# A change to a kernel

A Trainium2 kernel in Tile. Each change is traced through the code before it is run; then its result is given, and at the end why.

## The inputs

From the reference program:

~~~python
D_MODEL = 1024
BATCH = 1
SEQ = 256
DEPTH = 2
GRID_W = 64
CTX_LEN = 256
D_FF = 2816
N_MOD = 9
EPS = 1e-6
HY_C = 256
HY_GROUPS = 4
HY_ORDER = 2
HY_BANDS = 16
HY_EMB = 1 + 2 * HY_BANDS
HY_FFN = 64
HY_DECAY_TARGET = 1e-2
HY_FAST_PCT = 0.3
HY_SLOW_PCT = 1.5
HY_WINDOW_SHIFT = 0.05
SG_C = 256
SG_GROUPS = 4
SG_CHUNK = 128
MLA_HEADS = 8
MLA_NOPE = 64
MLA_ROPE = 32
MLA_V = 64
MLA_Q_RANK = 384
MLA_KV_RANK = 256
MLA_SCALE = (MLA_NOPE + MLA_ROPE) ** -0.5
ROPE_BASE = 10000.0
Q_BLOCK = 128
MIX_WIDTH = HY_C + SG_C + MLA_HEADS * MLA_V
OFF_SG = 3 * HY_C
OFF_Q = OFF_SG + 2 * SG_C
OFF_KV = OFF_Q + MLA_Q_RANK
OFF_KR = OFF_KV + MLA_KV_RANK
N_IN = OFF_KR + MLA_ROPE
kernel_name = "hybrid_hyena_sgu_mla_dit_trunk"
~~~

The reference program's inputs, by name, type and shape:

~~~text
x: float32 [1, 256, 1024]
c: float32 [1, 1024]
ctx: float32 [1, 256, 1024]
c_ctx: float32 [1024]
ada_w: float32 [2, 1024, 9216]
ada_b: float32 [2, 9216]
ffn1_wg: float32 [2, 1024, 2816]
ffn1_wu: float32 [2, 1024, 2816]
ffn1_wd: float32 [2, 2816, 1024]
w_in: float32 [2, 1024, 1952]
w_out: float32 [2, 1024, 1024]
hy_conv_w: float32 [2, 3, 768]
hy_conv_b: float32 [2, 768]
hy_w1: float32 [2, 33, 64]
hy_b1: float32 [2, 64]
hy_w2: float32 [2, 64, 64]
hy_b2: float32 [2, 64]
hy_w3: float32 [2, 64, 1024]
hy_freq: float32 [2, 2, 64]
hy_bias: float32 [2, 2, 256]
sg_ln_g: float32 [2, 256]
sg_ln_b: float32 [2, 256]
sg_w: float32 [2, 4, 128, 128]
sg_b: float32 [2, 4, 128]
mla_q_norm: float32 [2, 384]
mla_w_uq: float32 [2, 384, 768]
mla_kv_norm: float32 [2, 256]
mla_w_ukv: float32 [2, 256, 1024]
ffn2_wg: float32 [2, 1024, 2816]
ffn2_wu: float32 [2, 1024, 2816]
ffn2_wd: float32 [2, 2816, 1024]
final_norm: float32 [1024]
~~~

## The kernel

This version passes the check below. Parts that the changes do not touch are left out, as marked.

~~~python
import math
from contextlib import ExitStack
import numpy as np
import concourse.bass as bass
import concourse.tile as tile
from concourse import mybir
from concourse._compat import with_exitstack
F32 = mybir.dt.float32
F32R = mybir.dt.float32r
I32 = mybir.dt.int32
AF = mybir.ActivationFunctionType
ALU = mybir.AluOpType
AX = mybir.AxisListType
P = 128
D = 1024
KD = D // P
DEPTH = 2
# ... lines 18 to 24 left out
N_MOD = 9
# ... lines 26 to 38 left out
C_FW = C_ID + P
C_IV = C_FW + 512
C_TE = C_IV + 512
# ... lines 42 to 52 left out
F_END = F_KG + 2
# ... lines 54 to 72 left out
def tile_trunk(ctx: ExitStack, tc: tile.TileContext, xT, cT, ada_f, ada_w, w_up, w_dn, w_in, w_v, w_uq, w_ukv, w_out,
               cst, pp, fp, sgp, hyb, fnorm, out):
    nc = tc.nc
    V, A, G, PE = nc.vector, nc.scalar, nc.gpsimd, nc.tensor
    base = ctx.enter_context(tc.tile_pool(name="base", bufs=1))
    wp = ctx.enter_context(tc.tile_pool(name="wp", bufs=4))
    tp = ctx.enter_context(tc.tile_pool(name="tp", bufs=3))
    sm = ctx.enter_context(tc.tile_pool(name="sm", bufs=4))
    ps = ctx.enter_context(tc.tile_pool(name="ps", bufs=4, space=bass.MemoryType.PSUM))
    def bank(tag, bufs):
        return ps.tile([P, 512], F32, tag=tag, name=tag, bufs=bufs)
    def mm_bank():
        return bank("mm", 3)
    def dn_bank():
        return bank("dn", 2)
    def ms_bank():
        return bank("ms", 2)
    cw = base.tile([P, KD, 2], F32, name="cw")
    A.dma_start(out=cw, in_=cT)
    ppt = base.tile([P, DEPTH, F_END], F32, name="ppt")
    A.dma_start(out=ppt, in_=pp)
# ... lines 94 to 101 stand in the diff
    kre = base.tile([P, 2, 512], F32, name="kre")
    kim = base.tile([P, 2, 512], F32, name="kim")
    modv = [base.tile([P, N_MOD, 2, KD], F32, name=f"modv{l}") for l in range(DEPTH)]
    cc = base.tile([P, KD, 32], F32, name="cc")
    V.memset(cc, 0.0)
    pick = base.tile([P, 2, 32], F32, name="pick")
    V.memset(pick, 0.0)
# ... lines 109 to 124 stand in the diff
        raw = wp.tile([P, 1024], F32, tag="raw", name="raw", bufs=4)
# ... lines 126 to 141 stand in the diff
        t = sm.tile([P, 4], F32, tag="rt", name="rt")[:, :n]
        V.tensor_scalar(out=a, in0=srcs[0], scalar1=scale, scalar2=EPS, op0=ALU.mult, op1=ALU.add)
        for src in srcs[1:]:
            V.scalar_tensor_tensor(out=a, in0=src, scalar=scale, in1=a, op0=ALU.mult, op1=ALU.add)
        V.tensor_scalar(out=y.bitcast(I32), in0=a.bitcast(I32), scalar1=-0.5, scalar2=1597463007.0,
                        op0=ALU.mult, op1=ALU.add)
        for _ in range(3):
            V.scalar_tensor_tensor(out=t, in0=y, scalar=-0.5, in1=y, op0=ALU.mult, op1=ALU.mult)
# ... lines 150 to 158 stand in the diff
        return rsqrt([st[:, i * n:(i + 1) * n] for i in range(len(parts))], n, scale)
    def spread(col, n):
        bc = ms_bank()
        for j in range(n):
            PE.matmul(bc[:, j * P:(j + 1) * P], lhsT=col[:, j:j + 1].to_broadcast([P, P]), rhs=ident,
                      start=True, stop=True)
        return bc
    todo = [(l, m, k) for l in range(DEPTH) for m in (0, 1, 2, 3, 4, 7, 5, 6, 8) for k in range(KD)][2 * KD:]
    here, rows, sums = [], [], []
    def ada_load(tile_of):
        if todo:
            l, m, k = todo.pop(0)
            raw = tile_of()
            nc.sync.dma_start(out=raw, in_=ada_w[l, m, k])
            here.append((l, m, k, raw))
# ... lines 174 to 180 stand in the diff
                        V.tensor_scalar(out=sums[s], in0=raw, scalar1=cc[:, k, s:s + 1], scalar2=None, op0=ALU.mult)
                    else:
                        V.scalar_tensor_tensor(out=sums[s], in0=raw, scalar=cc[:, k, s:s + 1], in1=sums[s],
                                               op0=ALU.mult, op1=ALU.add)
            if k == KD - 1:
                p = bank("ad", 1)
                for s in range(2):
                    for q in range(4):
                        PE.matmul(p[32 * q:32 * q + 32, 0:256], lhsT=pick[:, s, :],
                                  rhs=sums[s][:, q * 256:(q + 1) * 256], start=(s == 0), stop=(s == 1))
                sums.clear()
                row = tp.tile([P, 256], F32, tag="arow", name="arow", bufs=2)
                A.copy(out=row, in_=p[:, :256])
                rows.append((l, m, row))
    def ada_flush():
        while rows:
            l, m, row = rows.pop(0)
            pt = ms_bank()
            for j in range(2):
                PE.transpose(pt[:, j * P:(j + 1) * P], row[:, j * P:(j + 1) * P], ident)
            src = pt[:, 0:256].rearrange("p (j q r) -> p j q r", j=2, q=4)
            for s in range(2):
                V.tensor_tensor(out=modv[l][:, m, s, :].rearrange("p (q j) -> p j q", j=2), in0=src[:, :, :, s],
# ... lines 204 to 224 stand in the diff
            for s in range(T // 256):
                c = slice(s * 256, (s + 1) * 256)
                A.activation(q[:, c], x[:, d, c], AF.Square)
            parts.append(q)
        else:
            sq = tp.tile([P, 512], F32, tag="t0", name="sq")
            A.activation(sq[:, :T], x[:, d, :T], AF.Square)
            eng.tensor_tensor(out=parts[0][:, :T], in0=parts[0][:, :T], in1=sq[:, :T], op=ALU.add)
    def norm(parts, T):
        with tc.manual_schedule(engines={DVE}):
            return spread(col_rstd(parts, T // P, 1.0 / D), T // P)
# ... lines 236 to 279 stand in the diff
            def step(k, which):
                c = slice(k * P, (k + 1) * P)
# ... lines 282 to 306 stand in the diff
        ps_ = [b() for b in banks]
        for (wh, wl), p, n in zip(ws, ps_, widths):
            for k in range(KD):
# ... lines 310 to 343 stand in the diff
            V.scalar_tensor_tensor(out=x[:, d, c], in0=psum[:, c], scalar=modv[l][:, m, s, d:d + 1], in1=x[:, d, c],
                                   op0=ALU.mult, op1=ALU.add)
    def ffn(l, f, T, h, nxt, steps, side=None):
        m0 = 6 * f
        with ExitStack() as es:
            fx = es.enter_context(tc.tile_pool(name=f"side{l}{f}", bufs=1, reuse_waits="tile"))
            fpool = es.enter_context(tc.tile_pool(name=f"ffn{l}{f}", bufs=1, reuse_waits="tile"))
            ah = fpool.tile([P, 8, 512], F32R, name="ah")
            al = fpool.tile([P, 8, 512], F32R, name="al")
            def tile_a():
                return fx.tile([P, 1024], F32, tag="araw", name="araw", bufs=3)
            def tile_s():
                return fx.tile([P, 1024], F32, tag="asum", name="asum", bufs=2)
# ... lines 357 to 402 stand in the diff
                ada_flush()
                for _ in range(min(n, left[0])):
                    while ahead[0] > 0 and len(here) < 3:
                        ada_load(tile_a)
# ... lines 407 to 413 stand in the diff
                        pass
                for i, m in enumerate(range(f0, f1)):
# ... lines 416 to 422 stand in the diff
                    V.tensor_tensor(out=a[:, :T], in0=sg[:, :T], in1=got[m, 1][:, :T], op=ALU.mult)
                    split(ah[:, i, :T], al[:, i, :T], a[:, :T])
# ... lines 425 to 430 stand in the diff
                n = f1 - f0
                for d in range(KD):
                    wh, wl = load_w(w_dn[l, f, d, :, f0 * P:f1 * P], n * P)
                    p = dn_bank()
                    for i in range(n):
                        c = slice(i * P, (i + 1) * P)
                        mm3(p[:, :T], (wh[:, c], wl[:, c]), (ah[:, i, :T], al[:, i, :T]), i == 0, i == n - 1)
                    slot(0 if end else 1)
                    residual(l, m0 + 2, d, T, p)
                    if end and h is not None:
                        if d == 0:
                            h.shifts()
                        h.ahead(d)
                    elif end:
                        squares(d, T, parts)
            assert left[0] == 0
            return h or parts
    def sine(o, p, b, f, a, n):
        V.tensor_scalar(out=a, in0=p, scalar1=b, scalar2=f, op0=ALU.add, op1=ALU.mult)
        V.tensor_scalar(out=n, in0=a, scalar1=1.0 / (2.0 * math.pi), scalar2=ROUND, op0=ALU.mult, op1=ALU.add)
        V.tensor_scalar(out=n, in0=n, scalar1=ROUND, scalar2=None, op0=ALU.subtract)
        for c in (TWO_PI_1, TWO_PI_2, TWO_PI_3):
            V.scalar_tensor_tensor(out=a, in0=n, scalar=-c, in1=a, op0=ALU.mult, op1=ALU.add)
        V.tensor_scalar(out=a, in0=a, scalar1=PI_IN, scalar2=-PI_IN, op0=ALU.min, op1=ALU.max)
        A.activation(o, a, AF.Sin)
    def filters(l, tile_of):
        small, w3, kt, work = tile_of(), tile_of(), tile_of(), tile_of()
        A.dma_start(out=small[0:64, 0:256], in_=cst[0:64, C_Z:C_END])
        A.dma_start(out=small[0:64, 256:256 + G_W3], in_=fp[l, :, 0:G_W3])
        A.dma_start(out=w3[0:64], in_=fp[l, :, G_W3:G_END])
        A.dma_start(out=kt, in_=cst[:, C_KT:C_Z])
        A.dma_start(out=work[0:1, 512:1024], in_=hyb[l])
# ... lines 463 to 477 left out
        hs = tile_of().rearrange("p (t c) -> p t c", t=2)
# ... lines 479 to 492 left out
        V.tensor_tensor(out=hs[0:1, 0, :], in0=hs[0:1, 0, :], in1=work[0:1, 512:1024], op=ALU.add)
        for dst, src, off, up in ((kre, hs, 0, 0), (kim, hd, 2 * P, 1)):
# ... lines 495 to 499 left out
            odd = tp.tile([P, 512], F32, tag="t0", name="odd")
            A.copy(out=odd, in_=pk[1])
            V.tensor_tensor(out=dst[:, 0, :], in0=odd, in1=pk[0], op=ALU.add)
            if up == 0:
                V.tensor_tensor(out=dst[:, 1, :], in0=pk[0], in1=odd, op=ALU.subtract)
            else:
                V.tensor_tensor(out=dst[:, 1, :], in0=odd, in1=pk[0], op=ALU.subtract)
            yield
    def mixing(l, mod, nxt):
        last = l == DEPTH - 1
        S = 1 if last else 2
        T = 256 * S
        NT = T // P
        with ExitStack() as es:
            pm = es.enter_context(tc.tile_pool(name=f"mix{l}", bufs=1, reuse_waits="tile"))
            z = pm.tile([P, 6, 512], F32, name="z")
            gu = pm.tile([P, 2, 512], F32, name="gu")
            ya = pm.tile([P, 4, 512], F32, name="ya")
            y = [z[:, 4], z[:, 5], gu[:, 0], gu[:, 1]] + [ya[:, i] for i in range(4)]
            qctx = ExitStack()
            pq = qctx.enter_context(tc.tile_pool(name=f"mixq{l}", bufs=1, reuse_waits="tile"))
            qh = pq.tile([P, 3, 512], F32R, name="qh")
            ql = pq.tile([P, 3, 512], F32R, name="ql")
            kh = pq.tile([P, 2, 512], F32R, name="kh")
            kl = pq.tile([P, 2, 512], F32R, name="kl")
            kr = pq.tile([P, 512], F32, name="kr")
            qt_ = pq.tile([P, C_KR - C_TE], F32, name="qt")
            tab = pq.tile([P, C_TE - C_FW], F32, name="tab")
            rkc = pq.tile([P, 4], F32, name="rkc")
            rqc = pq.tile([P, 4], F32, name="rqc")
            fwd = tab[:, 0:512].rearrange("p (e f) -> p e f", e=2)
            inv = tab[:, 512:1024].rearrange("p (e f n) -> p e f n", e=2, f=2)
            qtab = (qt_[:, 0:512], qt_[:, 512:1024])
# ... lines 533 to 539 stand in the diff
            rope = ph.tile([P, 2, 2, ROPE], F32, name="rope")
            def proj(i, n):
                return products([w_in[l, i]], [mm_bank], [n], hh, hl)[0]
            def gained(p, n, hi, lo, g, sq, first):
                A.activation(hi, p[:, :n], AF.Copy, scale=g)
                V.scalar_tensor_tensor(out=lo, in0=p[:, :n], scalar=g, in1=hi, op0=ALU.mult, op1=ALU.subtract)
                if first:
                    A.activation(sq[:, :n], p[:, :n], AF.Square)
                else:
                    t = tp.tile([P, 512], F32, tag="t0", name="gsq")
                    A.activation(t[:, :n], p[:, :n], AF.Square)
                    G.tensor_tensor(out=sq[:, :n], in0=sq[:, :n], in1=t[:, :n], op=ALU.add)
            first = mod.first([w_in[l, i] for i in range(3)], (512, 512, T))
            A.dma_start(out=rope, in_=cst[:, C_KR:C_KT].rearrange("p (b x r) -> p b x r", b=2, x=2))
            A.dma_start(out=sg, in_=sgp[l])
            A.dma_start(out=qt_, in_=cst[:, C_TE:C_KR])
            A.dma_start(out=tab, in_=cst[:, C_FW:C_TE])
            ksq = tp.tile([P, 512], F32, tag="ss0", name="ksq", bufs=1)
            for i in range(2):
                gained(first[i], 512, kh[:, i], kl[:, i], par[:, F_KG + i:F_KG + i + 1], ksq, i == 0)
            qsq = tp.tile([P, 512], F32, tag="ss7", name="qsq", bufs=1)
            for i in range(3):
                p = first[2] if i == 0 else proj(2 + i, T)
                gained(p, T, qh[:, i, :T], ql[:, i, :T], par[:, F_QG + i:F_QG + i + 1], qsq, i == 0)
            rk = col_rstd([ksq], 4, 1.0 / KV_RANK)
            V.tensor_copy(out=rkc, in_=rk)
            wv = [load_w(w_v[l, :, c0 * 288:c1 * 288], (c1 - c0) * 288) for c0, c1 in V_CUTS]
            mv = sm.tile([P, 4, 2], F32, tag="mv", name="mv")
            for tt in range(4):
                p = mm_bank()
# ... lines 570 to 581 left out
                if tt < 2:
                    rc, rs_ = tp.tile([P, 512], F32, tag="t0", name="rc"), tp.tile([P, 512], F32, tag="t1", name="rs")
                    src = p[:, 256:288].rearrange("p (a h d) -> p a h d", a=2, h=2)
# ... lines 585 to 595 left out
            rq = col_rstd([qsq], NT, 1.0 / Q_RANK)
            V.tensor_copy(out=rqc[:, :NT], in_=rq)
            rs = rsqrt([mv[:, :NT, 1]], NT, 1.0)
            for tt in range(NT):
                V.tensor_scalar(out=gv[:, tt], in0=gv[:, tt], scalar1=mv[:, tt, 0:1], scalar2=rs[:, tt:tt + 1],
                                op0=ALU.subtract, op1=ALU.mult)
                G.tensor_tensor(out=gv[:, tt], in0=gv[:, tt], in1=sg[:, S_G:S_G + 256], op=ALU.mult)
                G.tensor_tensor(out=gv[:, tt], in0=gv[:, tt], in1=sg[:, S_B:S_B + 256], op=ALU.add)
            def short(j):
                p = proj(5 + j, T)
                w = [par[:, F_CW + 3 * j + i:F_CW + 3 * j + i + 1] for i in range(3)]
                A.activation(z[:, j, :T], p[:, :T], AF.Identity, bias=par[:, F_CB + j:F_CB + j + 1], scale=w[1])
                p = p[:, :T].rearrange("p (s b t) -> p s b t", s=S, b=2)
                zj = z[:, j, :T].rearrange("p (s b t) -> p s b t", s=S, b=2)
                lo, hi = slice(0, 127), slice(1, 128)
                for b, (before, after) in enumerate(((0, 2), (2, 0))):
                    V.scalar_tensor_tensor(out=zj[:, :, b, hi], in0=p[:, :, b, lo], scalar=w[before],
                                           in1=zj[:, :, b, hi], op0=ALU.mult, op1=ALU.add)
                    V.scalar_tensor_tensor(out=zj[:, :, b, lo], in0=p[:, :, b, hi], scalar=w[after],
                                           in1=zj[:, :, b, lo], op0=ALU.mult, op1=ALU.add)
                    V.scalar_tensor_tensor(out=zj[:, :, b, 0:1], in0=p[:, :, 1 - b, 0:1], scalar=w[before],
                                           in1=zj[:, :, b, 0:1], op0=ALU.mult, op1=ALU.add)
            pt = ms_bank()
            for j in (4, 5, 0, 1, 2, 3):
                short(j)
                if j == 4:
                    for tt in range(4):
                        PE.transpose(pt[:, tt * P:(tt + 1) * P], krt[:, tt], ident)
                    A.copy(out=kr, in_=pt)
# ... lines 625 to 630 stand in the diff
                    for j in range(2):
                        g = 2 * i + j
                        PE.matmul(p[64 * j:64 * j + 64, tt * P:(tt + 1) * P], lhsT=gv[:, tt, g * 64:(g + 1) * 64],
                                  rhs=sg[:, S_W + (tt % 2) * 512 + g * P:S_W + (tt % 2) * 512 + (g + 1) * P],
                                  start=True, stop=True)
                t = tp.tile([P, 512], F32, tag="t0", name="sgt")
                bs = sg[:, S_BS + i * 256:S_BS + (i + 1) * 256]
                V.tensor_tensor(out=t[:, :T].rearrange("p (s q) -> p s q", s=S),
                                in0=p[:, :T].rearrange("p (s q) -> p s q", s=S),
                                in1=bs.unsqueeze(1).to_broadcast([P, S, 256]), op=ALU.add)
                G.tensor_tensor(out=gu[:, i, :T], in0=t[:, :T], in1=gu[:, i, :T], op=ALU.mult)
            hctx.close()
            mod.close()
            actx = ExitStack()
            pa = actx.enter_context(tc.tile_pool(name=f"mixa{l}", bufs=2, reuse_waits="tile"))
            vT = pa.tile([P, 2, 512], F32, name="vT", bufs=1)
            yre = pa.tile([P, 2, 512], F32, name="yre", bufs=1)
            yim = pa.tile([P, 2, 512], F32, name="yim", bufs=1)
            vv = pa.tile([P, 4, 512], F32, name="vv", bufs=1)
            def hyena(o):
                xe = []
                for c in range(2):
                    t = tp.tile([P, 512], F32, tag="t0", name="xeo")
                    xe.append(t[:, :T].rearrange("p (e s t) -> p e s t", e=2, s=S))
                    v = z[:, 4 + c, :T].rearrange("p (s b t) -> p s b t", s=S, b=2)
                    for e, op in enumerate((ALU.add, ALU.subtract)):
                        V.tensor_tensor(out=xe[c][:, e], in0=v[:, :, 0], in1=v[:, :, 1], op=op)
                for e in range(2):
                    pt = ms_bank()
# ... lines 660 to 675 left out
                        a = tp.tile([P, 512], F32, tag="t0", name="ya")[:, :T]
                        b = tp.tile([P, 512], F32, tag="t1", name="yb")[:, :T]
# ... lines 678 to 681 left out
                for c in range(2):
# ... lines 683 to 690 left out
                    t0 = tp.tile([P, 512], F32, tag="t0", name="yo")
                    t1 = tp.tile([P, 512], F32, tag="t1", name="yc")
# ... lines 693 to 699 left out
            def attention():
# ... lines 701 to 744 left out
                def turned(hp, s, e):
                    nk = keys(s)[1]
                    pT = pa.tile([P, 4, 256], F32, tag="pT", name="pT", bufs=4)
                    for qt, pr in enumerate(prs.pop((hp, s, e))):
                        pt = ms_bank()
# ... lines 750 to 778 left out
                for i, b in enumerate(blocks):
                    nxt = blocks[i + 2][0] if i + 2 < len(blocks) else None
                    if nxt is not None and nxt not in kas:
                        prepare(nxt)
                    if i + 1 < len(blocks):
                        scores(*blocks[i + 1])
                    if late is not None:
# ... lines 786 to 790 left out
                    yield
                values(*late)
            def both():
                for o in range(2):
                    yield from hyena(o)
            streams = [attention(), both()]
            while streams:
                for g in list(streams):
                    if next(g, "end") == "end":
                        streams.remove(g)
            actx.close()
            qctx.close()
            py = es.enter_context(tc.tile_pool(name=f"mixy{l}", bufs=1, reuse_waits="tile"))
            mod = Modulated(*nxt)
            mod.shifts()
            yh = py.tile([P, KD, 512], F32R, name="yh")
            yl = py.tile([P, KD, 512], F32R, name="yl")
# ... lines 808 to 813 stand in the diff
                for n, k in enumerate(order):
                    c = slice(k * P, (k + 1) * P)
                    for (wh, wl), p in zip(ws, pd):
                        mm3(p[:, :T], (wh[:, c], wl[:, c]), (yh[:, k, :T], yl[:, k, :T]), n == 0, n == KD - 1)
                for d, p in zip(ds, pd):
                    residual(l, 5, d, T, p)
                    mod.ahead(d)
            return mod
    h = ffn(0, 0, 512, None, (0, 3, 512), 48, lambda tile_of: filters(0, tile_of))
    A.dma_start(out=fnt, in_=fnorm)
    h = mixing(0, h, (0, 6, 512))
    h = ffn(0, 1, 512, h, (1, 0, 512), 40, lambda tile_of: filters(1, tile_of))
    h = ffn(1, 0, 512, h, (1, 3, 512), 40)
    h = mixing(1, h, (1, 6, 256))
    parts = ffn(1, 1, 256, h, None, 0)
    with tc.tile_pool(name="fin", bufs=1, reuse_waits="tile") as fi:
        xf = fi.tile([P, KD, 256], F32, name="xf")
        for k in range(KD):
            V.tensor_scalar(out=xf[:, k], in0=x[:, k, 0:256], scalar1=fnt[:, k:k + 1], scalar2=None, op0=ALU.mult)
        turned = {}
        for h in range(2):
            for t in range(2):
                pt = dn_bank() if h == 1 and t == 1 else mm_bank()
                for k in range(4):
                    PE.transpose(pt[:, k * P:(k + 1) * P], xf[:, 4 * h + k, t * P:(t + 1) * P], ident)
                turned[h, t] = pt
        r = col_rstd(parts, 2, 1.0 / D)
# ... lines 841 to 849 left out
def _constants():
# ... lines 851 to 856 left out
    for e, tab in enumerate((np.cos(ang), np.sin(ang))):
# ... lines 858 to 864 left out
    lo, hi = abs(math.log(1e-2) / 1.5), abs(math.log(1e-2) / 0.3)
# ... lines 866 to 876 left out
    an = np.stack([rows[:, None].astype(f4) * inv, cols[:, None].astype(f4) * inv], 0).astype(np.float64)
# ... lines 878 to 882 left out
    cos, sin = cos.reshape(ROPE, 512), sin.reshape(ROPE, 512)
    c[:, C_TE:C_TO] = SCALE * np.concatenate([np.ones((64, 512)), cos, sin])
    c[:, C_TO:C_KR] = SCALE * np.concatenate([cos, sin, np.ones((64, 512))])
    for b in range(2):
        k = slice(b * P, (b + 1) * P)
        c[:, C_KR + b * 64:C_KR + b * 64 + 64] = np.concatenate([cos[:, k].T, sin[:, k].T], 1)
    return c.astype(np.float32)
_SWAP = np.arange(ROPE).reshape(2, 2, ROPE // 4)[:, ::-1].reshape(-1)
def _tiles(w, m):
    k, n = w.shape[0] // P, w.shape[1] // m
    return np.ascontiguousarray(w.reshape(k, P, n, m).transpose(2, 1, 0, 3)).reshape(n, P, k * m)
def _layout(i):
    L = range(DEPTH)
    a = {k: np.asarray(v) for k, v in i.items()}
    o = {}
    xx = np.concatenate([a["x"][0][ORDER], a["ctx"][0][ORDER]], 0)
# ... lines 899 to 906 stand in the diff
    win, wv = [], []
    for l in L:
        w = a["w_in"][l]
        fm = np.concatenate([w[:, OFF_KV:OFF_KR], w[:, OFF_Q:OFF_KV], w[:, 0:OFF_SG + 256]], 1)
        win.append(_tiles(fm, P))
        wv.append(_tiles(np.concatenate([w[:, OFF_SG + 256:OFF_Q], w[:, OFF_KR:]], 1), 288)[0])
    o["w_in"] = np.stack(win)
    o["w_v"] = np.stack(wv)
    uq = []
    for l in L:
        w = a["mla_w_uq"][l].reshape(Q_RANK, HEADS, NOPE + ROPE)
# ... lines 918 to 922 left out
        uq.append(t.reshape(4, 2, P, 384).transpose(0, 2, 1, 3).reshape(4, P, 768))
    o["w_uq"] = np.stack(uq)
    ukv = []
    for l in L:
        w = a["mla_w_ukv"][l].reshape(KV_RANK, HEADS, 128)
        k = _tiles(w[:, :, :NOPE].reshape(KV_RANK, 512), P).transpose(1, 0, 2).reshape(P, 1024)
        v = _tiles(w[:, :, NOPE:].reshape(KV_RANK, 512), 512)[0]
        ukv.append(np.stack([k, v]))
    o["w_ukv"] = np.stack(ukv)
    o["w_out"] = np.stack([_tiles(a["w_out"][l], P) for l in L])
    o["cst"] = _constants()
    pp, fp, sgp = [], [], []
    for l in L:
# ... lines 936 to 946 left out
        ws = a["sg_w"][l].transpose(2, 0, 1)
# ... lines 948 to 976 left out
~~~

## The check

Each version is built for the chip and then run in the instruction-level simulator with its race detector on. The run must end, and the outputs must be finite and agree with the reference within bounds. A version can fail by a data race, a semaphore race, a deadlock, NaN or inf, wrong values, a read of memory that it has not written, or a refusal by the build. The simulator fills memory that was never written with NaN and refuses most reads of bytes that still belong to an earlier tile. Tile gives a tile its slot at its first write; tiles of one tag take their slots in the order in which the code first writes them, while other ready work may be reordered; a deadlock over slots is found when the kernel is built.

## Change 1, to the kernel above

~~~diff
--- before.py
+++ after.py
@@ -94,8 +94,6 @@
     ident = base.tile([P, P], F32, name="ident")
     A.dma_start(out=ident, in_=cst[:, C_ID:C_FW])
     x = base.tile([P, KD, 512], F32, name="x")
-    for k in range(0, KD, 2):
-        nc.sync.dma_start(out=x[:, k:k + 2, :], in_=xT[:, k:k + 2, :])
     fnt = base.tile([P, KD], F32, name="fnt")
     ones = base.tile([P, 1], F32, name="ones")
     V.memset(ones, 1.0)
@@ -109,16 +107,19 @@
     for s in range(2):
         V.memset(pick[:, s, s:s + 1], 1.0)
     A.activation(cc[:, :, 0:2], cw, AF.Silu)
+    fold = base.tile([P, 4], F32, name="fold")
+    two = ident.rearrange("p (a h r) -> p a h r", a=2, h=2)[:, :, :, 0:2]
+    V.tensor_tensor(out=fold.rearrange("p (h r) -> p h r", h=2), in0=two[:, 0], in1=two[:, 1], op=ALU.add)
     for l in range(DEPTH):
         for m in (1, 4, 7):
             V.tensor_scalar(out=ppt[:, l, m * 8:m * 8 + 8], in0=ppt[:, l, m * 8:m * 8 + 8], scalar1=1.0,
                             scalar2=None, op0=ALU.add)
     def split(hi, lo, src):
         return [A.copy(out=hi, in_=src).ins, V.tensor_tensor(out=lo, in0=src, in1=hi, op=ALU.subtract).ins]
-    behind = []
-    def queued():
+    behind, later = [], []
+    def queued(anchors):
         es = ExitStack()
-        for ins in behind:
+        for ins in anchors:
             es.enter_context(tc.issue_after(ins))
         return es
     def load_w(src, n):
@@ -126,16 +127,18 @@
         nc.sync.dma_start(out=raw[:, :n], in_=src)
         hi = wp.tile([P, 1024], F32R, tag="whi", name="whi")
         lo = wp.tile([P, 1024], F32R, tag="wlo", name="wlo")
-        with queued():
+        with queued(behind.pop(0) if len(behind) > 1 else behind[0] if behind else []):
             split(hi[:, :n], lo[:, :n], raw[:, :n])
         return hi, lo
-    DVE = mybir.EngineType.DVE
+    DVE, PE_, ACT, POOL = (getattr(mybir.EngineType, e) for e in ("DVE", "PE", "Activation", "Pool"))
     RIGHT = bass.opposite_side(tc.default_side)
     def mm3(o, w, a, first, last):
         (wh, wl), (ah, al) = w, a
         PE.matmul(o, lhsT=wh, rhs=ah, start=first, stop=False)
         PE.matmul(o, lhsT=wh, rhs=al, start=False, stop=False)
         PE.matmul(o, lhsT=wl, rhs=ah, start=False, stop=last)
+    def warm(func, src):
+        A.activation(sm.tile([P, 1], F32, tag="tab", name="tab"), src, func)
     def rsqrt(srcs, n, scale):
         a = sm.tile([P, 4], F32, tag="ra", name="ra")[:, :n]
         y = sm.tile([P, 4], F32, tag="ry", name="ry")[:, :n]
@@ -150,9 +153,11 @@
             V.tensor_tensor(out=t, in0=t, in1=a, op=ALU.mult)
             V.scalar_tensor_tensor(out=y, in0=t, scalar=1.5, in1=y, op0=ALU.add, op1=ALU.mult)
         return y
-    def col_rstd(parts, n, scale):
+    def col_rstd(parts, n, scale, between=None):
         st = ms_bank()
         for i, q in enumerate(parts):
+            if i > 0 and between is not None:
+                between()
             for j in range(n):
                 PE.matmul(st[:, i * n + j:i * n + j + 1], lhsT=q[:, j * P:(j + 1) * P], rhs=ones, start=True,
                           stop=True)
@@ -174,7 +179,7 @@
     def ada_sums(n, tile_of):
         for _ in range(n):
             l, m, k, raw = here.pop(0)
-            with queued():
+            with queued(later):
                 for s in range(2):
                     if k == 0:
                         sums.append(tile_of())
@@ -204,21 +209,20 @@
                                 in1=ppt[:, l, m * 8:m * 8 + 8].rearrange("p (q j) -> p j q", j=2), op=ALU.add)
             if m in (2, 8):
                 V.tensor_scalar(out=modv[l][:, m], in0=modv[l][:, m], scalar1=0.5, scalar2=None, op0=ALU.mult)
-    def ada_first(j, raws):
-        pa = bank("ad", 1)
-        for k in range(KD):
+    def ada_first(m, j, raws):
+        p = bank("ad", 1)
+        for k in range(0, KD, 2):
             for q in range(4):
-                c = (k % 2) * 512 + q * P
-                PE.matmul(pa[32 * q:32 * q + 32, 0:P], lhsT=cc[:, k, :], rhs=raws[k // 2][:, c:c + P],
-                          start=(k == 0), stop=(k == KD - 1))
+                c = (k % 4 + q // 2) * 256 + q % 2 * P
+                PE.matmul(p[32 * q:32 * q + 32, 0:P], lhsT=cc[:, k + q // 2, :], rhs=raws[k // 4][:, c:c + P],
+                          start=(k == 0), stop=(k == KD - 2))
         row = tp.tile([P, 256], F32, tag="arow", name="arow", bufs=2)
-        A.copy(out=row[:, :P], in_=pa[:, :P])
+        A.copy(out=row[:, :P], in_=p[:, :P])
+        yield
         pt = ms_bank()
-        PE.transpose(pt[:, :P], row[:, :P], ident)
-        src = pt[:, :P].rearrange("p (m h r) -> p m h r", m=2, h=2)
-        for s in range(2):
-            V.tensor_tensor(out=modv[0][:, 0:2, s, 2 * j:2 * j + 2], in0=src[:, :, :, s],
-                            in1=ppt[:, 0, 0:16].rearrange("p (m k) -> p m k", m=2)[:, :, 2 * j:2 * j + 2], op=ALU.add)
+        PE.matmul(pt[:, :4], lhsT=row[:, :P], rhs=fold, start=True, stop=True)
+        V.tensor_tensor(out=modv[0][:, m, :, 2 * j:2 * j + 2], in0=pt[:, :4].rearrange("p (h r) -> p r h", h=2),
+                        in1=ppt[:, 0, m * 8 + 2 * j:m * 8 + 2 * j + 2].unsqueeze(1).to_broadcast([P, 2, 2]), op=ALU.add)
     def squares(d, T, parts, eng=G):
         if d in (0, KD - 1):
             q = tp.tile([P, 512], F32, tag=f"ss{d}", name="ssum", bufs=1)
@@ -236,44 +240,63 @@
     def halves(T):
         return [slice(s * 256, (s + 1) * 256) for s in range(T // 256)]
     class Modulated:
-        def __init__(self, l, m, T):
-            self.l, self.m, self.T = l, m, T
+        def __init__(self, l, m, T, step=258):
+            self.l, self.m, self.T, self.step = l, m, T, step
             self.pool = ExitStack()
             pool = self.pool.enter_context(tc.tile_pool(name=f"h{l}{m}", bufs=1, reuse_waits="tile", side=RIGHT))
             self.hh = pool.tile([P, KD, 516], F32R, name="hh")
             self.hl = pool.tile([P, KD, 516], F32R, name="hl")
             self.parts = []
+            self.sh = pool.tile([P, 2, 2, KD], F32R, name="sh") if step == 256 else None
+            o = 0 if T == 512 else 258
+            self.high, self.low = self.hh[:, :, o:o + T], self.hl[:, :, o:o + T]
         def close(self):
             self.pool.close()
         def shifts(self):
             for s in range(self.T // 256):
-                c = slice(s * 258 + 256, s * 258 + 258)
+                c = slice(s * self.step + 256, s * self.step + 258)
                 src = modv[self.l][:, self.m, s, :].unsqueeze(2).to_broadcast([P, KD, 2])
                 A.copy(out=self.hh[:, :, c], in_=src)
                 V.tensor_tensor(out=self.hl[:, :, c], in0=src, in1=self.hh[:, :, c], op=ALU.subtract)
         def ahead(self, k):
             squares(k, self.T, self.parts)
+            self.ahead_high(k)
+            if k < KD - 1:
+                self.ahead_low(k)
+        def ahead_high(self, k):
             for s, c in enumerate(halves(self.T)):
-                o = slice(s * 258, s * 258 + 256)
-                g = modv[self.l][:, self.m + 1, s, k:k + 1]
-                A.activation(self.hh[:, k, o], x[:, k, c], AF.Copy, scale=g)
-                V.scalar_tensor_tensor(out=self.hl[:, k, o], in0=x[:, k, c], scalar=g, in1=self.hh[:, k, o],
+                A.activation(self.hh[:, k, s * self.step:s * self.step + 256], x[:, k, c], AF.Copy,
+                             scale=modv[self.l][:, self.m + 1, s, k:k + 1])
+        def ahead_low(self, k):
+            for s, c in enumerate(halves(self.T)):
+                o = slice(s * self.step, s * self.step + 256)
+                V.scalar_tensor_tensor(out=self.hl[:, k, o], in0=x[:, k, c],
+                                       scalar=modv[self.l][:, self.m + 1, s, k:k + 1], in1=self.hh[:, k, o],
                                        op0=ALU.mult, op1=ALU.subtract)
-        def full(self, bc, k):
-            t = tp.tile([P, 512], F32, tag="t0", name="nt")
-            for s, c in enumerate(halves(self.T)):
-                V.scalar_tensor_tensor(out=t[:, c], in0=x[:, k, c], scalar=modv[self.l][:, self.m + 1, s, k:k + 1],
-                                       in1=bc[:, c], op0=ALU.mult, op1=ALU.mult)
-            for s, c in enumerate(halves(self.T)):
-                b = modv[self.l][:, self.m, s, k:k + 1]
-                hi = A.activation(self.hh[:, k, c], t[:, c], AF.Identity, bias=b).ins
-                lo = V.scalar_tensor_tensor(out=self.hl[:, k, c], in0=t[:, c], scalar=b, in1=self.hh[:, k, c],
-                                            op0=ALU.add, op1=ALU.subtract).ins
-            if k == 3:
-                behind[:] = [hi, lo]
-        def first(self, srcs, widths):
+        def shift_parts(self, j):
+            c = slice(2 * j, 2 * j + 2)
+            split(self.sh[:, 0, :, c], self.sh[:, 1, :, c], modv[self.l][:, self.m, :, c])
+        def full(self, b, bc, k, anchors):
+            T = self.T
+            ts = []
+            for i in range(2):
+                t = tp.tile([P, 512], F32, tag="t0", name="nt")
+                (V if k + i == 0 else G).tensor_tensor(out=t[:, :T], in0=x[:, k + i, :T], in1=(b if k + i == 0 else bc)[:, :T],
+                                                       op=ALU.mult)
+                ts.append(t)
+            for i, t in enumerate(ts):
+                for s, c in enumerate(halves(T)):
+                    g, h = (modv[self.l][:, self.m + j, s, k + i:k + i + 1] for j in (1, 0))
+                    if i == 0:
+                        A.activation(t[:, c], t[:, c], AF.Identity, bias=h, scale=g)
+                    else:
+                        V.tensor_scalar(out=t[:, c], in0=t[:, c], scalar1=g, scalar2=h, op0=ALU.mult, op1=ALU.add)
+            for i, t in enumerate(ts):
+                ins = split(self.high[:, k + i], self.low[:, k + i], t[:, :T])
+            anchors.append(ins)
+        def first(self, srcs, widths, wait=(12, 30)):
+            T = self.T
             bc = tp.tile([P, 512], F32, tag="ss7", name="bc", bufs=1)
-            A.copy(out=bc[:, :self.T], in_=norm(self.parts, self.T)[:, :self.T])
             ws = [load_w(src, 1024) for src in srcs]
             banks = iter((mm_bank, mm_bank, mm_bank, dn_bank, dn_bank, lambda: bank("ad", 1)))
             got = [(w, [next(banks)() for _ in halves(n)]) for w, n in zip(ws, widths)]
@@ -282,25 +305,47 @@
                 for part in range(3):
                     for (wh, wl), ps_ in which:
                         for s, p in enumerate(ps_):
-                            h = (self.hl if part == 2 else self.hh)[:, k, s * 258:(s + 1) * 258]
+                            h = (self.hl if part == 2 else self.hh)[:, k, s * self.step:(s + 1) * self.step]
                             PE.matmul(p[:, :258], lhsT=(wl if part == 1 else wh)[:, c], rhs=h,
                                       start=k == 0 and part == 0, stop=k == KD - 1 and part == 2)
-            for k in range(KD - 2):
-                step(k, got)
-            for g in got:
-                for k in (KD - 2, KD - 1):
-                    step(k, [g])
-            for k in range(KD):
-                self.full(bc, k)
-            outs = []
-            for (_, ps_), n in zip(got, widths):
+                            yield
+            def steps():
+                n = KD - 2 if T == 512 else 2
+                for k in range(n):
+                    yield from step(k, got)
+                for g in got:
+                    for k in range(n, KD):
+                        yield from step(k, [g])
+            mms = steps()
+            def go(n):
+                for _ in range(n):
+                    next(mms, None)
+            with tc.manual_schedule(engines={PE_, DVE}):
+                col = col_rstd(self.parts, T // P, 1.0 / D, lambda: go(wait[0]))
+                self.ahead_low(KD - 1)
+                go(wait[1])
+                b = spread(col, T // P)
+            A.copy(out=bc[:, :T], in_=b[:, :T])
+            with tc.manual_schedule(engines={PE_}):
+                go(1000)
+            outs, anchors = [], []
+            def end(i):
                 t = tp.tile([P, 512], F32, tag="t1", name="np")
                 b = sm.tile([P, 2], F32, tag="nb2", name="nb2")
-                for s, (p, c) in enumerate(zip(ps_, halves(n))):
+                for s, p in enumerate(got[i][1]):
                     A.copy(out=b[:, s:s + 1], in_=p[:, 256:257])
-                    V.tensor_tensor(out=t[:, c], in0=p[:, :256], in1=bc[:, c], op=ALU.mult)
+                for p, c in zip(got[i][1], halves(T)):
+                    ins = V.tensor_tensor(out=t[:, c], in0=p[:, :256], in1=bc[:, c], op=ALU.mult).ins
+                for s, c in enumerate(halves(widths[i])):
                     A.activation(t[:, c], t[:, c], AF.Identity, bias=b[:, s:s + 1])
                 outs.append(t)
+                later[:] = [ins]
+            with tc.manual_schedule(engines={DVE, ACT, POOL}):
+                for k in range(0, KD, 2):
+                    self.full(b, bc, k, anchors)
+                    for _ in range(((0, 0, 1, 3) if T == 256 else (0, 1, 1, 1))[k // 2]):
+                        end(len(outs))
+            behind[:] = [anchors[1], anchors[1], anchors[2]]
             return outs
     def products(srcs, banks, widths, hh, hl):
         ws = [load_w(src, 1024) for src in srcs]
@@ -310,34 +355,116 @@
                 c = slice(k * P, (k + 1) * P)
                 mm3(p[:, :n], (wh[:, c], wl[:, c]), (hh[:, k, :n], hl[:, k, :n]), k == 0, k == KD - 1)
         return ps_
-    def first_products(srcs, banks, widths, hh, hl, make):
-        ws = [load_w(src, 1024) for src in srcs]
-        ps_ = [b() for b in banks]
-        front, back = make
-        todo_ = list(zip(ws, ps_, widths))
-        def highs(k, which):
-            c = slice(k * P, (k + 1) * P)
-            for (wh, wl), p, n in which:
-                PE.matmul(p[:, :n], lhsT=wh[:, c], rhs=hh[:, k, :n], start=k == 0, stop=False)
-                PE.matmul(p[:, :n], lhsT=wl[:, c], rhs=hh[:, k, :n], start=False, stop=False)
-        def lows(k, which):
-            c = slice(k * P, (k + 1) * P)
-            for (wh, wl), p, n in which:
-                PE.matmul(p[:, :n], lhsT=wh[:, c], rhs=hl[:, k, :n], start=False, stop=k == KD - 1)
-        front(0)
-        for k in range(KD - 2):
-            front(k + 1)
-            highs(k, todo_)
-            back(k)
-            lows(k, todo_)
-        front(KD - 1)
-        back(KD - 2)
-        back(KD - 1)
-        for t in todo_:
-            for k in (KD - 2, KD - 1):
-                highs(k, [t])
-                lows(k, [t])
-        return ps_
+    def opening(h, tile_of, ah, al):
+        l, m, T = h.l, h.m, h.T
+        raws, rows_, ws = [], [], []
+        def load_x(j):
+            nc.sync.dma_start(out=x[:, 2 * j:2 * j + 2, :], in_=xT[:, 2 * j:2 * j + 2, :])
+        def load_ada(i, j):
+            raws.append([tile_of(i, j) for _ in range(2)])
+            for a, raw in enumerate(raws[-1]):
+                nc.sync.dma_start(out=raw, in_=ada_f[i, j, a])
+        def load(i):
+            raw = wp.tile([P, 1024], F32, tag="raw", name="raw", bufs=4)
+            nc.sync.dma_start(out=raw, in_=w_up[l, 0, i // 2, i % 2])
+            if i < 3:
+                hi = wp.tile([P, 1024], F32R, tag="whi", name="whi")
+                lo = wp.tile([P, 1024], F32R, tag="wlo", name="wlo")
+            else:
+                hi, lo = (t[:, 2 * i - 4:2 * i - 2].rearrange("p a b -> p (a b)") for t in (ah, al))
+            ws.append((hi, lo, raw))
+        load_x(0)
+        load_ada(0, 0)
+        for i in range(3):
+            load(i)
+        for j in range(1, 4):
+            load_x(j)
+            load_ada(0, j)
+        for j in range(4):
+            if j < 3:
+                load(3 + j)
+            load_ada(1, j)
+        def step(i, ks, p):
+            wh, wl, _ = ws[i]
+            for k in ks:
+                c = slice(k * P, (k + 1) * P)
+                mm3(p, (wh[:, c], wl[:, c]), (h.high[:, k], h.low[:, k]), k == 0, k == KD - 1)
+        with tc.manual_schedule(engines={PE_, DVE, ACT, POOL}):
+            for k in range(2):
+                squares(k, T, h.parts)
+            for _ in ada_first(1, 0, raws[0]):
+                pass
+            for k in range(2):
+                h.ahead_high(k)
+                h.ahead_low(k)
+                split(*ws[k])
+            split(*ws[2])
+            g1 = [mm_bank() for _ in range(3)]
+            for j in range(3):
+                step(0, (2 * j, 2 * j + 1), g1[0])
+                for k in (2 * j + 2, 2 * j + 3):
+                    squares(k, T, h.parts)
+                fin = ada_first(1, j + 1, raws[j + 1])
+                next(fin)
+                step(1, (2 * j,), g1[1])
+                next(fin, None)
+                step(1, (2 * j + 1,), g1[1])
+                step(2, (2 * j, 2 * j + 1), g1[2])
+                for k in (2 * j + 2, 2 * j + 3):
+                    h.ahead_high(k)
+                    h.ahead_low(k)
+            col = col_rstd(h.parts, T // P, 1.0 / D)
+            for i in range(3, 6):
+                split(*ws[i])
+            for i in range(3):
+                step(i, (6, 7), g1[i])
+            def shift():
+                for k in range(KD):
+                    c = slice(k * P, (k + 1) * P)
+                    for i in range(3):
+                        for part in range(2):
+                            PE.matmul(sv[:, i, :, :, k], lhsT=ws[i][part][:, c], rhs=h.sh[:, :, :, k], start=part == 0,
+                                      stop=part == 1)
+                        yield
+            bc = tp.tile([P, 512], F32, tag="ss7", name="bc", bufs=1)
+            for j in range(3):
+                fin = ada_first(0, j, raws[4 + j])
+                next(fin)
+                if j == 0:
+                    A.copy(out=bc, in_=spread(col, T // P))
+                next(fin, None)
+                h.shift_parts(j)
+            anchors, outs = [], []
+            h.full(bc, bc, 0, anchors)
+            fin = ada_first(0, 3, raws[7])
+            next(fin)
+            sh = ms_bank()
+            sv = sh[:, 0:96].rearrange("p (i s a k) -> p i a s k", i=3, s=2, a=2)
+            share = shift()
+            g2 = [bk() for bk in (dn_bank, dn_bank, mm_bank)]
+            for j in range(4):
+                if j == 2:
+                    for p in g1:
+                        t = tp.tile([P, 512], F32, tag="t1", name="np")
+                        V.tensor_tensor(out=t, in0=p, in1=bc, op=ALU.mult)
+                        outs.append(t)
+                if j > 1:
+                    h.full(bc, bc, 2 * j, anchors)
+                for i in range(3):
+                    for k in (2 * j, 2 * j + 1):
+                        step(3 + i, (k,), g2[i])
+                        next(share, None)
+                if j == 0:
+                    next(fin, None)
+                    h.shift_parts(3)
+                    h.full(bc, bc, 2, anchors)
+            r = sm.tile([P, 6], F32, tag="shs", name="shs", bufs=1)
+            later[:] = [V.tensor_reduce(out=r, in_=sh[:, 0:96].rearrange("p (g k) -> p g k", k=2 * KD), axis=AX.X, op=ALU.add).ins]
+            for i, t in enumerate(outs):
+                for s, c in enumerate(halves(T)):
+                    A.activation(t[:, c], t[:, c], AF.Identity, bias=r[:, 2 * i + s:2 * i + s + 1])
+        behind[:] = [anchors[2]]
+        return outs + g2
     def residual(l, m, d, T, psum):
         for s in range(T // 256):
             c = slice(s * 256, (s + 1) * 256)
@@ -357,46 +484,16 @@
             def tile_b():
                 return fx.tile([P, 1024], F32, tag="filt", name="filt", bufs=7)
             tiles = [(m, j) for m in range(MF) for j in range(2)]
+            calm = 2
             if h is None:
-                h = Modulated(l, m0, T)
-                hh, hl = h.hh, h.hl
-                first = [[tile_b() for _ in range(4)]]
-                for k, raw in enumerate(first[0]):
-                    nc.sync.dma_start(out=raw, in_=ada_f[0, k])
-                parts = []
-                for k in range(KD):
-                    squares(k, 512, parts, V)
-                bc = norm(parts, 512)
-                hs = {}
-                def front(k):
-                    if k % 2 == 0:
-                        j = k // 2
-                        if j < 3:
-                            first.append([t() for t in ([tile_a] * 3 + [tile_b], [tile_b] * 2 + [tile_s] * 2, [tile_b] * 4)[j]])
-                            for i, raw in enumerate(first[j + 1]):
-                                nc.sync.dma_start(out=raw, in_=ada_f[j + 1, i])
-                    if k == 0:
-                        ada_first(0, first[0])
-                    t = tp.tile([P, 512], F32, tag="t0", name="nt")
-                    g = tp.tile([P, 512], F32, tag="t1", name="nh")
-                    V.tensor_tensor(out=t, in0=x[:, k], in1=bc, op=ALU.mult)
-                    for s, c in enumerate(halves(T)):
-                        V.tensor_scalar(out=g[:, c], in0=t[:, c], scalar1=modv[l][:, m0 + 1, s, k:k + 1],
-                                        scalar2=modv[l][:, m0, s, k:k + 1], op0=ALU.mult, op1=ALU.add)
-                    hs[k] = g, A.copy(out=hh[:, k, :T], in_=g).ins
-                    if k % 2 == 1 and k < 7:
-                        ada_first(k // 2 + 1, first[k // 2 + 1])
-                def back(k):
-                    g, ins = hs.pop(k)
-                    low = V.tensor_tensor(out=hl[:, k, :T], in0=g, in1=hh[:, k, :T], op=ALU.subtract).ins
-                    if k == 3:
-                        behind[:] = [ins, low]
-                banks = [mm_bank, mm_bank, dn_bank, dn_bank]
-                got = dict(zip(tiles, first_products([w_up[l, f, m, j] for m, j in tiles[:4]], banks, [T] * 4, hh, hl,
-                                                     (front, back))))
+                h = Modulated(l, m0, T, 256)
+                hh, hl = h.high, h.low
+                got = dict(zip(tiles, opening(h, lambda i, j: (tile_b, tile_b, tile_b, tile_a, tile_s, tile_b, tile_b, tile_a)[4 * i + j](), ah, al)))
+                calm = 3
             else:
-                hh, hl = h.hh, h.hl
-                got = dict(zip(tiles, h.first([w_up[l, f, m, j] for m, j in tiles[:3]], [T] * 3)))
+                hh, hl = h.high, h.low
+                n = 3 if T == 512 else 4
+                got = dict(zip(tiles, h.first([w_up[l, f, m, j] for m, j in tiles[:n]], [T] * n)))
             gen = side(tile_b) if side is not None else iter(())
             left, ahead = [steps], [steps]
             def slot(n):
@@ -407,7 +504,8 @@
                         ahead[0] -= 1
                     ada_sums(1, tile_s)
                     left[0] -= 1
-                next(gen, None)
+                if n > 0 or calm == 2:
+                    next(gen, None)
             for ch, (f0, f1) in enumerate(CHUNKS):
                 if ch == len(CHUNKS) - 1:
                     for _ in gen:
@@ -416,7 +514,7 @@
                     for j in range(2):
                         if (m, j) not in got:
                             got[m, j] = products([w_up[l, f, m, j]], [mm_bank], [T], hh, hl)[0]
-                    slot(2)
+                    slot(2 if m >= calm else 0)
                     sg = tp.tile([P, 512], F32, tag="t0", name="sg")
                     a = tp.tile([P, 512], F32, tag="t1", name="a")
                     A.activation(sg[:, :T], got[m, 0][:, :T], AF.Silu)
@@ -425,6 +523,8 @@
                 ada_flush()
                 end = ch == len(CHUNKS) - 1
                 if end:
+                    if nxt is not None and nxt[1] == 3:
+                        warm(AF.Gelu, sg[:, 0:1])
                     h.close()
                     h = Modulated(*nxt) if nxt is not None else None
                     parts = []
@@ -533,7 +633,7 @@
             par = ppt[:, l]
             hctx = ExitStack()
             ph = hctx.enter_context(tc.tile_pool(name=f"mixh{l}", bufs=1, reuse_waits="tile"))
-            hh, hl = mod.hh, mod.hl
+            hh, hl = mod.high, mod.low
             sg = ph.tile([P, S_END], F32, name="sg")
             gv = ph.tile([P, 4, 256], F32, name="gv")
             krt = ph.tile([P, 4, P], F32, name="krt")
@@ -625,6 +725,7 @@
             for i in range(2):
                 p = proj(11 + i, T)
                 A.activation(gu[:, i, :T], p[:, :T], AF.Gelu)
+            warm(AF.Exp, gu[:, 1, 0:1])
             for i in range(2):
                 p = dn_bank()
                 for tt in range(NT):
@@ -808,6 +909,7 @@
             order = (2, 3, 0, 1, 4, 5, 6, 7)
             for k in order:
                 split(yh[:, k, :T], yl[:, k, :T], y[k][:, :T])
+            warm(AF.Silu, ya[:, 3, 0:1])
             for ds, banks in (((0, 1, 2), (mm_bank, mm_bank, dn_bank)),) + tuple(((d,), (mm_bank,)) for d in range(3, KD)):
                 ws = [load_w(w_out[l, d], 1024) for d in ds]
                 pd = [b() for b in banks]
@@ -899,8 +1001,8 @@
     o["xT"] = xx.T.reshape(KD, P, 512).transpose(1, 0, 2)
     o["cT"] = np.stack([a["c"][0], a["c_ctx"]]).reshape(2, KD, P).transpose(2, 1, 0)
     o["ada_w"] = a["ada_w"].reshape(DEPTH, KD, P, N_MOD, D).transpose(0, 3, 1, 2, 4)
-    o["ada_f"] = a["ada_w"][0, :, :2 * D].reshape(KD, P, 2, 4, 2, P).transpose(3, 0, 1, 2, 4, 5)
-    o["ada_f"] = o["ada_f"].reshape(4, 4, 2, P, 512).transpose(0, 1, 3, 2, 4).reshape(4, 4, P, 1024)
+    first = np.stack([a["ada_w"][0, :, m * D:(m + 1) * D] for m in (1, 0)])
+    o["ada_f"] = first.reshape(2, 2, 4, P, 4, 256).transpose(0, 4, 1, 3, 2, 5).reshape(2, 4, 2, P, 1024)
     o["w_up"] = np.stack([np.stack([np.stack([_tiles(a[f"ffn{f}_w{g}"][l], P) for g in "gu"], 1) for f in (1, 2)])
                           for l in L])
     o["w_dn"] = np.stack([np.stack([_tiles(a[f"ffn{f}_wd"][l], P) for f in (1, 2)]) for l in L])
~~~

### Trace

1. Inventory, in diff order.
- The x load at the top goes; `xT` is now loaded by `load_x` in `opening`.
- New base tile `fold` [128,4]; `queued` takes anchors; `later` added; `warm` writes tag `tab`.
- `col_rstd` gains `between`; `ada_sums` queues behind `later`.
- `ada_first` becomes a generator on PSUM tags `ad` (1) and `ms` (2), ending in a matmul with `fold`.
- `Modulated` gains `step`, `sh`, `high`, `low`, `ahead_high/low`, `shift_parts`, a new `full` and a new `first` with manual order.
- `first_products` is replaced by `opening`: tags raw, whi, wlo, filt, araw, asum, mm, dn, ms, ad, t0, t1, ss0, ss7, arow, ra, ry, rt, shs.
- `ffn` calls `opening`, uses four sources at T=256, and gates `gen` with `calm`.
- `mixing` uses `mod.high/low`; three `warm` calls are added. `ada_f` is laid out anew.

2. Does the new `ada_f` match `ada_first`? The array is (i, j, a, p, kk, 256 columns), with row block k=4a+kk. For k=6, q=3: `raws[1]`, c=(2+1)*256+128=896, `cc[:, 7]`. That is row block 7, column half 1. For k=0, q=1: c=128, block 0, half 1. Quadrant q=2a+h holds even blocks for a=0 and odd blocks for a=1. `start=(k == 0)` and `stop=(k == KD - 2)` cover each quadrant's four matmuls. Indices agree.

3. Does `fold` join them? `ident` split as (a h r) with r cut to 0:2 puts a one at partition 64a+32h+r, column 2h+r. Row.T @ fold adds a=0 and a=1. The result (h r) is viewed as (r h) and lands in `modv[0][:, m, :, 2j:2j+2]`. `first` stacks m=1 then m=0, and the calls use `raws[0..3]` with m=1 and `raws[4..7]` with m=0. Closed; `fold` is written before any read.

4. Shift sums: `sv` is (i s a k) in 96 columns. Each (k, i) pair has two matmuls, start then stop, with nothing else in that bank in between. The second start of another pair clears bits of closed groups only, and data stays. Yields: 8*3=24; `next(share, None)` runs 4*3*2=24 times. Call n uses k=n//3, so j=0 uses k=0,1 and j=1 uses k=2,3. k=6,7 come at j=3, after `shift_parts(3)`. The reduction over 16 gives column 2i+s. Arithmetic holds.

5. DMA slots on SP. `filt` has 7 buffers: j=0..2 of i=0 take six, then four more, the eighth waiting on `raws[0]`, read early. `araw` has 3: the fourth waits for `ada_first(1, 3)`, whose own data came earlier. `raw` has 4: load 4 waits for `split(*ws[0])`, load 5 for `split(*ws[1])`, both needing only early DMAs. No cycle through SP.

6. PSUM tag `mm` in `opening`: `mm_bank` has `bufs` 3. `g1 = [mm_bank() for _ in range(3)]` takes all three, first written by `step(0..2)`. Then `g2 = [bk() for bk in (dn_bank, dn_bank, mm_bank)]` makes a fourth `mm` tile, `g2[2]`. Who frees a slot, and when? The readers of `g1` are `V.tensor_tensor(out=t, in0=p, in1=bc, ...)` under `if j == 2:`.

7. When is `g2[2]` first written? Run j=0: i=0 gives `step(3, (0,))` and `step(3, (1,))` into `g2[0]`, i=1 into `g2[1]`, i=2 `step(5, (0,), g2[2])`. That matmul needs a slot at j=0, two trips before the reader of `g1[0]` stands in the code.

8. That alone need not hang, since DVE could run ahead of PE. What stands on DVE between? All of it is inside `with tc.manual_schedule(engines={PE_, DVE, ACT, POOL})`, so the code order binds on both engines, as the interleaving here is built to need. At the end of j=0: `next(fin, None)` issues `PE.matmul(pt[:, :4], lhsT=row[:, :P], rhs=fold, ...)` after `step(5, ...)` on PE. It then issues `V.tensor_tensor(out=modv[0][:, m, :, 6:8], in0=pt...)` on DVE, which waits for it. `h.shift_parts(3)` follows, its DVE subtract reading the same `modv`. Only afterwards, at j=2, comes DVE's read of `g1[0]`.

9. The cycle: `step(5, (0,))` on PE waits for the slot of `g1[0]`. The slot waits for DVE's j=2 product. That stands on DVE behind the `modv` add of `fin`. The add waits for the `fold` matmul, which stands on PE behind `step(5, (0,))`. Does `fin` perhaps finish earlier? The call before `sh = ms_bank()` is only `next(fin)`, which stops at `yield` after the `A.copy`. Only the call under `if j == 0:`, placed after the i loop, resumes it. The cycle stands.

10. A second, independent edge: at j=1 `step(3, (2,))` needs `high[:, 2]` from `full(bc, bc, 2, ...)`. This hangs off POOL, ACT and DVE after the same `modv` add, so it is stuck too. Could `g2[2]` take another slot? Here tag `mm` has only its own buffers, and all three `mm` slots belong to `g1`, each read only at j=2. None is free.

11. `first` at T=512: banks mm 3, dn 2, ad 1 for six halves. `col_rstd` and `spread` use `ms`. `bc` is written by `A.copy` before `full` reads it. The writes of `high` over `hh[:, :, 0:512]` come after all partial products in code order, so Tile's WAR tracking orders them. For T=256, `high` is columns 258:514, clear of 0:258.

12. `first` at T=256 makes four `t1` outputs against 3 buffers. The fourth waits for the Silu read of the first output, which is outside the manual block. Whether ACT may pull that read ahead of the block's own activations is not shown by the printed lines. This could be another stall over slots, later than the first.

13. Other places: `warm` reads written data. At the end of ffn, `sg` has just been written by Silu and is still live. `r` in `opening` is a four-byte SBUF tile fed by a VectorE reduction from PSUM, with one PSUM input, which is legal.

14. Weighing. The arithmetic of the new first modulation and shift sums comes out right. The `mm` cycle in `opening` does not depend on data or timing, only on manual order being the code order, and it comes before any output. The build's slot search is expected to find it. The forecast is a deadlock.

Verdict before the run: it deadlocks (chance of passing: 10 in 100).

### Result

The version deadlocked.

~~~text
DeadlockException: Deadlock detected!
Tile nt_623 (needed by I-624, InstTensorTensor from kernel.py::284) is waiting for a slot of tag 't0' of pool 'tp' (bufs=3); all of that tag's slots are held by nt_573, nt_575, nt_621.
Tile araw_804 (needed by I-805, InstDMACopy from kernel.py::177) is waiting for a slot of tag 'araw' (without tag= or offset=, a tile's tag is its name) of pool 'side00' (bufs=3); all of that tag's slots are held by araw_794, araw_796, araw_798.
Tile mm_537 (needed by I-558, InstMatmult from kernel.py::137) is waiting for a slot of tag 'mm' (without tag= or offset=, a tile's tag is its name) of pool 'ps' (bufs=3); all of that tag's slots are held by mm_211, mm_212, mm_213.
Tile raw_909 (needed by I-910, InstDMACopy from kernel.py::127) is waiting for a slot of tag 'raw' (without tag= or offset=, a tile's tag is its name) of pool 'wp' (bufs=4); all of that tag's slots are held by raw_732, raw_763, raw_823, raw_854.
If the tiles on a line above must be live at the same time, raise bufs= for their tag or give some of them another tag.
  line 1073, in kernel: with tile.TileContext(nc) as tc:
~~~

## Trying a fix

Steps 6 to 9 found it. `mm_537` is `g2[2]`, I-558 its first matmul in `step(5, (0,), g2[2])`, and `mm_211`, `mm_212`, `mm_213` are `g1`. One repair is to give `g2[2]` a bank already free at j=0; tag `ad` has one after `next(fin)`.

~~~diff
--- before.py
+++ after.py
@@ -442,5 +442,5 @@
             sv = sh[:, 0:96].rearrange("p (i s a k) -> p i a s k", i=3, s=2, a=2)
             share = shift()
-            g2 = [bk() for bk in (dn_bank, dn_bank, mm_bank)]
+            g2 = [bk() for bk in (dn_bank, dn_bank, lambda: bank("ad", 1))]
             for j in range(4):
                 if j == 2:
~~~

The `ad` bank frees at the `A.copy` of `ada_first(0, 3)`, ahead of `step(5, (0,))` in the manual order, so the cycle goes. PSUM stays at 3+2+2+1 = 8 banks. `g2[2]` is read at m=2, and `calm = 3` keeps `ada_sums` off `ad` until m=3. The other waiting tiles look like followers of the stall. The risk left is the fourth `t1` output of `first` at T=256, or left-out lines. Chance of passing: 85 in 100.

The patched version was refused by the build.

~~~text
DOES NOT COMPILE: (Matmult: I-541)Source Kernel "kernel:"File "kernel.py",line 426 [INTERNAL_ERROR] [NCC_IXCG864] ISA check failed
 6# 0x0000557D3BF7059B in bin/walrus_driver
[cut]
~~~

### A second try, on top of the first

The first fault is gone and one it hid shows: the build now gets past the slots to an ISA check; the output is cut and names no rule. I-541 is counted from `mm_537`, the last tile of `g2`: I-538 to I-540 are `mm3` of `step(3, (0,))`, so I-541 is the first matmul of `shift()`. Its F32R `rhs`, `h.sh[:, :, :, k]`, has steps 16 and 8, and its output `sv[:, i, :, :, k]` steps 8 and 16. Every other printed F32R matmul runs both over unit-step columns, so the stepped innermost dimension is likely refused. The change set it off with `[P, 2, 2, KD]` and the `k`-innermost `sv`. The repair makes the four columns of each k contiguous on both sides, with `shift_parts` and the reduction following; patching one side would leave the other stepped.

~~~diff
--- before.py
+++ after.py
@@ -248,5 +248,5 @@
             self.hl = pool.tile([P, KD, 516], F32R, name="hl")
             self.parts = []
-            self.sh = pool.tile([P, 2, 2, KD], F32R, name="sh") if step == 256 else None
+            self.sh = pool.tile([P, KD, 4], F32R, name="sh") if step == 256 else None
             o = 0 if T == 512 else 258
             self.high, self.low = self.hh[:, :, o:o + T], self.hl[:, :, o:o + T]
@@ -276,5 +276,5 @@
         def shift_parts(self, j):
             c = slice(2 * j, 2 * j + 2)
-            split(self.sh[:, 0, :, c], self.sh[:, 1, :, c], modv[self.l][:, self.m, :, c])
+            split(self.sh[:, c, 0:2], self.sh[:, c, 2:4], modv[self.l][:, self.m, :, c].rearrange("p s k -> p k s"))
         def full(self, b, bc, k, anchors):
             T = self.T
@@ -424,5 +424,5 @@
                     for i in range(3):
                         for part in range(2):
-                            PE.matmul(sv[:, i, :, :, k], lhsT=ws[i][part][:, c], rhs=h.sh[:, :, :, k], start=part == 0,
+                            PE.matmul(sv[:, i, k, :], lhsT=ws[i][part][:, c], rhs=h.sh[:, k, :], start=part == 0,
                                       stop=part == 1)
                         yield
@@ -440,5 +440,5 @@
             next(fin)
             sh = ms_bank()
-            sv = sh[:, 0:96].rearrange("p (i s a k) -> p i a s k", i=3, s=2, a=2)
+            sv = sh[:, 0:96].rearrange("p (i k c) -> p i k c", i=3, k=KD)
             share = shift()
             g2 = [bk() for bk in (dn_bank, dn_bank, lambda: bank("ad", 1))]
@@ -460,5 +460,5 @@
                     h.full(bc, bc, 2, anchors)
             r = sm.tile([P, 6], F32, tag="shs", name="shs", bufs=1)
-            later[:] = [V.tensor_reduce(out=r, in_=sh[:, 0:96].rearrange("p (g k) -> p g k", k=2 * KD), axis=AX.X, op=ALU.add).ins]
+            later[:] = [V.tensor_reduce(out=r.rearrange("p (i s) -> p i s", i=3), in_=sh[:, 0:96].rearrange("p (i t s) -> p i s t", i=3, s=2), axis=AX.X, op=ALU.add).ins]
             for i, t in enumerate(outs):
                 for s, c in enumerate(halves(T)):
~~~

Both sides of the shift matmul now name four adjacent columns, an even count. Column 32i+4k+2a+s still holds one term, and the reduction over the 16 values of t gives column 2i+s as before, so values and sizes stay. The risks are a rule other than the step, since the message names none, a build limit on the reduction's four-dimensional view, or a later refusal or wrong value behind this one. Chance of passing: 80 in 100.

The patched version passed the check.

The pass confirms both repairs together: with `g2[2]` on tag `ad` the slot cycle is cured, and with four adjacent columns per k on both sides the shift matmul builds. It was not run on a chip. No run tested the `sh` side or the `sv` side alone, so which step was refused is not proven. The move adds only the waits of sharing the one `ad` bank: the first write of `g2[2]` waits for the `A.copy` of `ada_first(0, 3)`, and a later group on `ad` waits until `g2[2]` is read at m=2.

## Why change 1 failed

The rule that decides the slot fault comes from the code's counts and order: where manual order binds the engines, a tile beyond `bufs` may be first written only where neither the last use of the tile it replaces nor anything ahead of that use on its own engine waits, directly or through other engines, for work queued behind that write. Before the change, `first_products` took two `mm` and two `dn` banks, with no slot to win back and no manual order around its matmuls.

The second fault has a rule as far as the runs bear it out: an F32R matmul that steps over columns in `rhs` and output was refused, and the same products over adjacent columns built. Which of the two sides the build objects to is not shown, nor whether it objects to the step or to the two nested dimensions, since the second patch also turned two dimensions of two columns into one of four. Before the change `first_products` had no separate shift matmul: `front` added the shift in its `V.tensor_scalar`. In `first`, the shift went in, and still does, as two adjacent columns of `hh` and `hl`, inside matmuls over 258 adjacent columns.

On a chip. The build stops while the instructions are being ordered, so no program exists and nothing reaches a chip.

The trace in hindsight. Steps 6 to 9 decided the deadlock, and they hold.

Step 10 is false at "A second, independent edge". `step(3, (2,))` waits for `full(bc, bc, 2, ...)`, whose DVE part stands behind the same `modv` add, so it is downstream of the one cycle. Its shift columns, 2:4, were already written by `ada_first(0, 1, ...)`, and its gain columns by `ada_first(1, 1, ...)`. The step also places POOL's part after the `modv` add, but POOL's products in `full` read only `x` and `bc`.

Step 4 checked the flags, the count and the sums of the shift matmuls, and these held. It did not look at the steps of the F32R operand and of the output, where the second fault lay.

The doubt in step 12, the fourth `t1` output at T=256, is settled for this schedule: the patched version passes, and neither patch touches `first`.

To carry over. When a change puts several engines under manual order, list for each pool tag the first write of the tile beyond `bufs` and the last use of the tile it replaces. Then check that neither that use nor anything ahead of it on its own engine waits, directly or through other engines, for work queued behind that write. For each new matmul, also write out the steps and counts of its moving operand and its output, and compare them with those of matmuls of the same dtype that already build.
